# A change to a kernel

A Trainium2 kernel in Tile. Each change is traced through the code before it is run; then its result is given, and at the end why.

## The inputs

From the reference program:

~~~python
D_MODEL = 1024
BATCH = 1
SEQ = 256
DEPTH = 2
HEAD_DIM = 64
ROT_DIM = HEAD_DIM // 4
ROPE_THETA = 500000.0
NORM_EPS = 1e-6
NEG_INF = -1e30
Q_BLOCK = 128
NSA_HEADS = 8
NSA_GROUPS = 2
NSA_HPG = NSA_HEADS // NSA_GROUPS
CMP_LEN = 32
CMP_STRIDE = 16
CMP_HIDDEN = 256
SLC_LEN = 64
SLC_TOPN = 8
WINDOW = 256
SB_HEADS = 8
GLA_HEADS = 4
GLA_DK = 64
GLA_DV = 128
GLA_RANK = 16
GLA_TAU = 16.0
GLA_CHUNK = 64
FOX_HEADS = 8
BRANCH_WIDTH = 512
N_BRANCH = 4
D_FF = 4 * D_MODEL
NSA_QW = NSA_HEADS * HEAD_DIM
NSA_KVW = NSA_GROUPS * HEAD_DIM
SB_W = SB_HEADS * HEAD_DIM
FOX_W = FOX_HEADS * HEAD_DIM
SPLITS = (NSA_QW, NSA_KVW, NSA_KVW, NSA_KVW, NSA_KVW, NSA_KVW, NSA_KVW, NSA_HEADS * 3,
          SB_W, SB_W, SB_W,
          GLA_HEADS * GLA_DK, GLA_HEADS * GLA_DK, GLA_HEADS * GLA_DV, GLA_RANK, GLA_HEADS * GLA_DV,
          FOX_W, FOX_W, FOX_W, FOX_HEADS,
          N_BRANCH * D_MODEL)
D_IN = sum(SPLITS)
GRID_W = 64
CTX_LEN = 256
N_MIXERS = 2
GQA_HEADS = 16
def setup_inputs(seed=0):
    out = dict(first_inputs(seed))
    for name, value in second_inputs(seed + 1).items():
        if name != "x":
            out[name + "_2"] = value
    return out
def setup_inputs(seed=0):
    import zlib
    import numpy as np
    out = dict(_drawn_inputs(seed))
    spreads = {}
    factors = {'b_gate': 8.0,
     'nsa_cmp_pos_k': 8.0,
     'nsa_cmp_pos_v': 2.741,
     'gla_b_alpha': 3.336,
     'gla_norm': 6.631,
     'fox_b_f': 2.712,
     'norm_final': 2.959,
     'ctx_2': 3.538,
     'gqa_q_norm_2': 8.0,
     'gqa_k_norm_2': 8.0,
     'mla_q_norm_2': 8.0,
     'mla_kv_norm_2': 8.0}
    for name, (base, spread) in spreads.items():
        noise = np.random.default_rng([zlib.crc32(name.encode()), seed]).standard_normal(out[name].shape)
        drawn = base * np.exp(spread * noise) if base else spread * noise
        out[name] = jnp.asarray(drawn.astype(out[name].dtype))
    for name, factor in factors.items():
        out[name] = (out[name] * factor).astype(out[name].dtype)
    return out
~~~

## The kernel

This version passes the check below. Parts that the changes do not touch are left out, as marked.

~~~python
import numpy as np
import concourse.bacc as _bacc
import concourse.bass as bass
import concourse.tile as tile
from concourse import mybir
F32 = mybir.dt.float32
F32R = mybir.dt.float32r
I32 = mybir.dt.int32
U8 = mybir.dt.uint8
AF = mybir.ActivationFunctionType
OP = mybir.AluOpType
PSUM = bass.MemoryType.PSUM
D = 1024
T = 256
# ... lines 15 to 23 left out
def _cols(w, kt, cw):
    k, n = w.shape
    a = w.reshape(k // (kt * 128), kt, 128, n // cw, cw).transpose(3, 0, 2, 1, 4)
    return np.ascontiguousarray(a).reshape(-1, 128, kt * cw)
# ... lines 28 to 48 left out
class Pack:
    def __init__(self):
        self.parts, self.at, self.n = [], {}, 0
    def add(self, name, a):
        a = np.asarray(a, np.float32).reshape(128, -1)
        self.at[name] = (self.n, self.n + a.shape[1])
        self.parts.append(a)
        self.n += a.shape[1]
    def array(self):
        return np.ascontiguousarray(np.concatenate(self.parts, axis=1))
def _consts1():
# ... lines 60 to 77 left out
    cm = np.zeros((128, 2, 16))
# ... lines 79 to 91 left out
    fx = np.zeros((128, 8))
# ... lines 93 to 96 left out
    sel = np.zeros((128, 32))
    for q in range(4):
        sel[q * 32 + np.arange(32), np.arange(32)] = 1.0
    c.add("sel", sel)
    inv = np.zeros((128, 1))
    f = np.array(500000.0, np.float32) ** (-np.arange(0, 16, 2, dtype=np.float32) / np.float32(16))
# ... lines 103 to 107 left out
def _gla_w():
    w = np.zeros((128, 9, 128), np.float32)
    j = np.arange(128)[:, None]
    t = np.arange(128)[None, :]
    w[:, 0] = (j > t)
    w[:, 8] = (j <= t)
    for li in range(1, 8):
# ... lines 115 to 118 left out
        w[:, li] = np.where(right, (j > m) & (j <= t), (j > t) & (j <= m))
    return np.ascontiguousarray((w / 16.0).reshape(128, 9 * 128))
def _gla_mask():
    m = np.zeros((128, 8, 128), np.float32)
    s = np.arange(128)[:, None]
    t = np.arange(128)[None, :]
# ... lines 125 to 129 left out
def _rot_pairs(rows, half):
    rt = np.zeros((128, 128))
    for r in rows:
        for d in range(half):
            rt[r + d + half, r + d] = -1.0
            rt[r + d, r + d + half] = 1.0
    return rt
def _grid(rot_dim):
    rows = T // 64
    row = np.repeat(np.arange(rows, dtype=np.float32), 64)
    col = np.tile(np.arange(64, dtype=np.float32), rows)
    ax = rot_dim // 2
    inv = np.array(10000.0, np.float32) ** (-np.arange(0, ax, 2, dtype=np.float32) / np.float32(ax))
    ang = np.concatenate([np.tile((row[:, None] * inv[None, :]).T, (2, 1)), np.tile((col[:, None] * inv[None, :]).T, (2, 1))])
    return np.cos(ang), np.sin(ang)
def _consts2():
    c = Pack()
    cg, sg = _grid(64)
    c.add("rotg", _rot_pairs([0, 32, 64, 96], 16))
# ... lines 149 to 160 stand in the diff
    c.add("bones", bo)
    return c
def host_block2(a, r):
    r["ctxT"] = np.ascontiguousarray(a["ctx_2"][0].T.reshape(8, 128, T).transpose(1, 0, 2)).reshape(128, 8 * T)
    for l in range(L):
        r[f"wada{l}"] = _cols(a["w_ada_2"][l], 1, 1024)
        r[f"w1m{l}"] = _cols(a["mlp_w1_2"][l], 8, 128)
    r["w2m0"] = _cols(a["mlp_w2_2"][0], 8, 128)
    r["w2m1"] = _cols(a["mlp_w2_2"][1], 1, 1024)
    heads = [h for m in range(2) for j in range(4) for h in (2 * m * 4 + j, (2 * m + 1) * 4 + j)]
    qc = np.concatenate([np.arange(h * 64, h * 64 + 64) for h in heads])
    w = a["gqa_w_qkv_2"][0]
    r["wqk"] = _cols(np.concatenate([w[:, 1024:1280], w[:, qc]], axis=1), 8, 128)
# ... lines 174 to 186 stand in the diff
    r["wuv"] = _cols(np.ascontiguousarray(w[:, :, 64:]).reshape(256, 1024), 2, 512)
    r["wom"] = _cols(a["mla_w_o_2"][0], 8, 128)
    v = Pack()
    v.add("cc", np.stack([a["c_2"][0], a["c_ctx_2"]], axis=1).reshape(8, 128, 2).transpose(1, 0, 2))
    for l in range(L):
        v.add(f"bada{l}", _pvec(a["b_ada_2"][l]))
        for j in range(2):
            v.add(f"lng{l}{j}", _pvec(a["ln_g_2"][l, j]))
            v.add(f"lnb{l}{j}", _pvec(a["ln_b_2"][l, j]))
    v.add("qn", np.tile(a["gqa_q_norm_2"][0], 2))
    v.add("kn", np.tile(a["gqa_k_norm_2"][0], 2))
    v.add("mqn", _pvec(a["mla_q_norm_2"][0]))
    v.add("mkn", _pvec(a["mla_kv_norm_2"][0]))
    r["vec2"] = v.array()
    c = _consts2()
    r["cst2"] = c.array()
    return {"vec2": v.at, "cst2": c.at}
def host_arrays(a):
# ... lines 205 to 207 left out
    r["pos"] = np.ascontiguousarray(np.broadcast_to(a["positions"], (128, T)))
    perm = _fm_perm()
    tm = np.concatenate([np.arange(s, e) for s, e in TM_COLS])
    nsa_rows = np.concatenate([np.arange(h * 64, h * 64 + 64) for i in range(4) for h in (i, i + 4)])
    at = None
    for l in range(L):
        w = a["w_in"][l]
        r[f"wtm{l}"] = _cols(w[:, tm], 2, TM_W)
        wp = w[:, perm]
        r[f"win{l}"] = np.concatenate([
            _cols(wp[:, j * 256:j * 256 + 256], *((4, 256) if j in TM_CHUNKS else (8, 128))) for j in range(wp.shape[1] // 256)])
        br = []
        for n in BR_ORDER:
# ... lines 221 to 223 left out
            br.append(_cols(b, 4, 256))
        r[f"wbr{l}"] = np.concatenate(br)
        r[f"wout{l}"] = _cols(a["w_out"][l], 8, 128)
        r[f"wff1{l}"] = _cols(a["w_ff1"][l], 8, 128)
        r[f"wff2{l}"] = _cols(a["w_ff2"][l], 1, 1024)
        r[f"wc1{l}"] = np.concatenate([
            _cols(a["nsa_cmp_wk1"][l], 4, 256), _cols(a["nsa_cmp_wv1"][l], 4, 256)])
# ... lines 231 to 233 left out
        v.add("bgate", _pvec(np.concatenate([a["b_gate"][l][n * 1024:(n + 1) * 1024] for n in BR_ORDER])))
        v.add("gnorm", _pvec(a["gla_norm"][l]))
        v.add("bf", np.broadcast_to(a["fox_b_f"][l], (128, 8)))
        pe = np.stack([a["nsa_cmp_pos_k"][l], a["nsa_cmp_pos_v"][l]])
        pe = pe.reshape(2, 16, 2, 64).transpose(3, 0, 2, 1)
        v.add("pe", np.concatenate([pe, pe]))
        w2 = np.stack([a["nsa_cmp_wk2"][l], a["nsa_cmp_wv2"][l]])
        v.add("w2", w2.reshape(2, 2, 128, 64).transpose(2, 0, 1, 3))
        r[f"vec{l}"] = v.array()
        at = v.at
        r[f"wal{l}"] = np.concatenate([a["gla_w_alpha"][l], a["gla_b_alpha"][l][None]]).astype(np.float32)
    c = _consts1()
    r["cst"] = c.array()
# ... lines 247 to 252 left out
class Prog:
    def __init__(self, nc, tc, aps, at, dbg=None):
        self.nc, self.tc, self.i, self.at = nc, tc, aps, at
# ... lines 256 to 259 left out
    def act(self, out, in_, func=AF.Copy, bias=0.0, scale=1.0, accum=None):
        if accum is not None:
            return self.nc.scalar.activation(out, in_, func, bias=bias, scale=scale, accum_out=accum)
        return self.nc.scalar.activation(out, in_, func, bias=bias, scale=scale)
    def tt(self, out, a, b, op):
        return self.nc.vector.tensor_tensor(out=out, in0=a, in1=b, op=op)
    def ts(self, out, a, s1, op0, s2=None, op1=None):
        if op1 is None:
            return self.nc.vector.tensor_scalar(out=out, in0=a, scalar1=s1, scalar2=None, op0=op0)
        return self.nc.vector.tensor_scalar(out=out, in0=a, scalar1=s1, scalar2=s2, op0=op0, op1=op1)
    def stt(self, out, a, s, b, op0, op1):
        return self.nc.vector.scalar_tensor_tensor(out=out, in0=a, scalar=s, in1=b, op0=op0, op1=op1)
    def mm(self, out, lhsT, rhs, start=True, stop=True):
        return self.nc.tensor.matmul(out, lhsT, rhs, start=start, stop=stop, skip_group_check=True)
    def tp(self, out, in_):
        n = in_.shape[0]
        return self.nc.tensor.transpose(out, in_, self.ident[:n, :n])
    def mm3(self, out, lh, ll, rh, rl, start, stop):
        self.mm(out, lh, rh, start, False)
        self.mm(out, lh, rl, False, False)
        self.mm(out, ll, rh, False, stop)
    def load(self, ap, kt, cw):
        raw = self.rawp.tile([128, 1024], F32, tag="raw", name="raw")
        self.nc.sync.dma_start(raw[:, :kt * cw], ap)
        return raw[:, :kt * cw].rearrange("p (k c) -> p k c", k=kt)
    def split(self, v):
        _, a, b = v.shape
        hi = self.hip.tile([128, 1024], F32R, tag="hi", name="hi")
        lo = self.lop.tile([128, 1024], F32R, tag="lo", name="lo")
        h = hi[:, :a * b].rearrange("p (k c) -> p k c", k=a)
        q = lo[:, :a * b].rearrange("p (k c) -> p k c", k=a)
        self.act(h, v)
        self.tt(q, v, h.bitcast(F32), OP.subtract)
        return h, q
    def gtile(self):
        return self.psp.tile([128, 2, 256], F32, tag="g", name="g", bufs=3)
    def fm8(self, src, j, xh, xl):
        ps = self.gtile()
# ... lines 298 to 303 left out
        ps = self.gtile()
# ... lines 305 to 312 left out
        return self.bp.tile(shape, dt, tag="A", name=name, bufs=self.nA)
    def y8(self, shape, dt=F32, name="y"):
        return self.bp.tile(shape, dt, tag="Y", name=name, bufs=self.nY)
    def small(self, shape, name="sm", dt=F32, tag="small", bufs=12):
        return self.scp.tile(shape, dt, tag=tag, name=name, bufs=bufs)
    def rsq(self, ps, n, scale):
        t = self.small([128, n], "rsq_in", tag="rsqi", bufs=2)
        self.ts(t[:], ps, scale, OP.mult, EPS, OP.add)
        r = self.small([128, n], "rsq", tag="rsqo", bufs=3)
        self.nc.gpsimd.tensor_tensor(out=r[:], in0=t[:], in1=self.neghalf[:, 0:1].broadcast_to([128, n]), op=OP.pow)
        return r
# ... lines 324 to 342 left out
        at = self.at["cst"]
# ... lines 344 to 353 left out
    def rope_tables(self):
# ... lines 355 to 372 left out
        for _ in range(3):
# ... lines 374 to 378 left out
        src = ang
        for p in parts:
            self.stt(r, kh, -float(p), src[:], OP.mult, OP.add)
            self.stt(r, k, -float(p), r, OP.mult, OP.add)
            src = r
# ... lines 384 to 386 left out
        self.act(k, r, AF.Sin, scale=0.5)
        self.tt(k, k, k, OP.mult)
        self.ts(self.cos[:], k, -2.0, OP.mult, 1.0, OP.add)
    def layer1(self, l):
# ... lines 391 to 398 left out
        I = self.i
# ... lines 400 to 402 left out
        col = self.psp.tile([128, 512], F32, tag="o", name="ncol", bufs=1)
# ... lines 404 to 406 left out
        rb = self.bp.tile([128, T], F32, tag="rb", name="rb", bufs=1)
# ... lines 408 to 438 left out
        hb = self.scp.tile([128, 32], F32, tag="hb", name="hb", bufs=1)
        self.ts(hb[:], v("bgate"), 0.5, OP.mult)
        def branch(bi, y):
# ... lines 442 to 450 left out
            for j in range(2):
                for e in range(2):
# ... lines 453 to 462 left out
                    else:
                        tmp = self.scp.tile([128, 2, T], F32, tag="tmp", name="tmp", bufs=2)
# ... lines 465 to 472 left out
        ps = self.fm8(win, C_GLQ, xh, xl)
# ... lines 474 to 477 left out
        ps = self.fm8(win, C_GLK, xh, xl)
# ... lines 479 to 493 left out
        ps = self.fm8(win, C_KCVC, xh, xl)
        self.tt(kcv[:], ps[:], rbb, OP.mult)
        kcbd, vbt = self.compress(l, kcv, v)
        kbd = self.a4([128, 2, 2, T], name="kbd")
# ... lines 498 to 536 left out
        col = self.psp.tile([128, 512], F32, tag="o", name="fcol", bufs=1)
# ... lines 538 to 542 left out
        r2b = self.bp.tile([128, T], F32, tag="rb", name="r2b", bufs=1)
# ... lines 544 to 549 left out
            t = self.scp.tile([128, 2, T], F32, tag="tmp", name="relu", bufs=2)
# ... lines 551 to 573 left out
            t = self.scp.tile([128, 2, T], F32, tag="tmp", name="ffo", bufs=2)
# ... lines 575 to 582 left out
    def sumsq(self, x, kt, col):
        sq = []
        for k in range(0, kt, 2):
            q = self.scp.tile([128, 2, T], F32, tag="sq", name="sq", bufs=2)
# ... lines 587 to 600 left out
        self.act(tmp, tmp, AF.Exp, scale=-1.0)
        self.act(tmp, tmp, AF.Ln, bias=1.0)
        self.stt(out, u, 0.0, tmp, OP.min, OP.subtract)
    def gla_decay(self, l, tm):
        nc = self.nc
        ps = self.psp.tile([128, 512], F32, tag="t", name="alr_ps", bufs=2)
# ... lines 607 to 613 left out
        ps = self.psp.tile([128, 2, T], F32, tag="t", name="la_ps", bufs=2)
        for t in range(2):
            self.mm(ps[:, t, :], alr[:, t * 128:t * 128 + 128], wal[:])
        tmp = self.scp.tile([128, 2, T], F32, tag="tmp", name="latmp", bufs=2)
        la = self.scp.tile([128, 2, T], F32, tag="tmp", name="la", bufs=2)
        self.log_sigmoid(la[:], ps[:], tmp[:])
        hl = self.a4([128, 2, 2, T], F32R, name="lahl")
# ... lines 621 to 623 left out
    def fox_decay(self, l, tm, bf):
# ... lines 625 to 627 left out
        tmp = self.small([128, 2, 8], "foxt", tag="foxf", bufs=2)
# ... lines 629 to 633 left out
        ps = self.psp.tile([128, 512], F32, tag="t", name="fc_ps", bufs=2)
# ... lines 635 to 706 left out
    def gla_attn(self, l, glq, glk, glv, glg, la_h, la_l, gn):
# ... lines 708 to 753 left out
        for pr in range(2):
# ... lines 755 to 759 left out
            sq = self.scp.tile([128, 2, T], F32, tag="sq", name="glsq", bufs=2)
            self.act(sq[:], o[:], AF.Square)
            col = self.psp.tile([128, 512], F32, tag="s", name="glcol", bufs=2)
# ... lines 763 to 768 left out
            tmp = self.scp.tile([128, 2, T], F32, tag="tmp", name="gltmp", bufs=2)
            self.tt(tmp[:], o[:], sg[:, 2 * pr:2 * pr + 2, :], OP.mult)
            self.tt(tmp[:], tmp[:], rbp[:], OP.mult)
            s2 = slice(2 * pr, 2 * pr + 2)
# ... lines 773 to 776 left out
    def compress(self, l, kcv, v):
# ... lines 778 to 783 left out
        for kv in range(2):
            for g in range(2):
                gs = slice(g * 64, g * 64 + 64)
                for par in range(2):
                    src = kcv[gs, kv, :]
# ... lines 789 to 791 left out
        hs = self.scp.tile([128, 2, 256], F32, tag="tmp", name="hsb", bufs=2)
# ... lines 793 to 801 left out
        ps = self.psp.tile([128, 128], F32, tag="t", name="hps", bufs=2)
# ... lines 803 to 822 left out
        ps = self.psp.tile([128, 128], F32, tag="t", name="kps", bufs=2)
# ... lines 824 to 838 left out
        ps = self.psp.tile([128, 64], F32, tag="t", name="vps", bufs=2)
# ... lines 840 to 845 left out
    def rope(self, ps, cosr, sinr, dst, bd):
        raw = self.scp.tile([128, 2, T], F32, tag="sq", name="rraw", bufs=2)
# ... lines 848 to 852 left out
        b = self.scp.tile([128, 2, T], F32, tag="tmp", name="rb2", bufs=2)
# ... lines 854 to 861 left out
    def attn_pair(self, q, kbd, vcol, o, gate=None, bias=None, start=False, stop=False):
        nc = self.nc
        mask = self.c("mask").rearrange("p (a b) -> p a b", a=2)
        Ps = []
        for t in range(2):
            nk = 128 * (t + 1)
# ... lines 868 to 872 left out
            P = self.scp.tile([128, 2, 256], F32, tag="P", name="P", bufs=2)
            st = self.small([128, 6], "st", tag="st", bufs=4)
# ... lines 875 to 901 left out
    def nsa_attn(self, l, nq, kbd, kcbd, vbt, tm):
# ... lines 903 to 909 left out
        ps = self.psp.tile([128, 2, 2, 4, 16], F32, tag="s", name="scps", bufs=2)
# ... lines 911 to 913 left out
        P = self.scp.tile([128, 2, 8, 16], F32, tag="P", name="cP", bufs=2)
        mx = self.small([128, 2, 8], "cmx", tag="cmx", bufs=2)
        pv = ps[:].rearrange("p t g i c -> p t (g i) c")
        for t in range(2):
            cm = c("cmask")[:, t * 16:t * 16 + 16].unsqueeze(1).broadcast_to([128, 8, 16])
# ... lines 919 to 923 left out
        self.act(P3, P3, AF.Exp, scale=0.125)
        sm = self.small([128, 16], "csm", tag="cmx", bufs=2)
# ... lines 926 to 931 left out
        tp = self.psp.tile([128, 256], F32, tag="t", name="cpt", bufs=2)
# ... lines 933 to 957 left out
    def block1(self, layers=L):
        nc, tc = self.nc, self.tc
        with tc.tile_pool(name="blk1", bufs=1) as bp, tc.tile_pool(name="scr1", bufs=2) as scp:
# ... lines 961 to 979 left out
    def ada_init(self):
# ... lines 981 to 984 left out
        self.v2 = lambda k: vec[:, self.at["vec2"][k][0]:self.at["vec2"][k][1]]
        cc = self.v2("cc").rearrange("p (k v) -> p k v", v=2)
        self.sc = self.cp.tile([128, 8, 32], F32, name="silu_c")
# ... lines 988 to 995 left out
    def ada(self, l, r):
        ba = self.v2(f"bada{l}").rearrange("p (r g j) -> p r g j", r=3, g=4)
        mod = self.modt[l]
        ps = self.psp.tile([128, 512], F32, tag="o", name="adaps", bufs=1)
# ... lines 1000 to 1004 left out
        row = self.scp.tile([128, 512], F32, tag="tmp", name="adarow", bufs=2)
        self.act(row[:], ps[:])
        tp = self.psp.tile([128, 4, 4, 32], F32, tag="o", name="adatp", bufs=1)
        for j in range(4):
            self.tp(tp[:, j].rearrange("p a b -> p (a b)"), row[:, j * 128:j * 128 + 128])
        for vv in range(2):
            self.tt(mod[:, r, :, :, vv], tp[:, :, :, vv].rearrange("p j g -> p g j"), ba[:, r], OP.add)
        if r != 1:
            a = 8 if r == 0 else 32
            m = self.mod[l][:, a:a + 8, :]
            self.ts(m, m, 1.0, OP.add)
# ... lines 1016 to 1019 left out
    def w16(self, dt=F32R, name="w16"):
        return self.bp.tile([128, 8, 512], dt, tag="H", name=name, bufs=2)
    def modulate(self, X, sc, sh, hh, hl, toks):
        for k in range(8):
            for vv, s in toks:
                t = self.scp.tile([128, T], F32, tag="mo", name="mo", bufs=3)
                self.act(hh[:, k, s], X[:, k, s], AF.Identity, scale=sc[:, k, vv:vv + 1], bias=sh[:, k, vv:vv + 1])
                self.ts(t[:], X[:, k, s], sc[:, k, vv:vv + 1], OP.mult, sh[:, k, vv:vv + 1], OP.add)
                self.tt(hl[:, k, s], t[:], hh[:, k, s].bitcast(F32), OP.subtract)
    def layer_norm(self, X, toks, g, b, sc=None, sh=None, hh=None, hl=None):
# ... lines 1030 to 1033 left out
        col = self.psp.tile([128, 512], F32, tag="t", name="lncol", bufs=2)
        for k in range(8):
            for t in range(n):
                self.mm(col[:, t:t + 1], X[:, k, lo + t * 128:lo + t * 128 + 128], self.ones, k == 0 and t == 0, k == 7)
        mu = self.small([128, 4], "mu", tag="mu", bufs=2)
        self.ts(mu[:, :n], col[:, :n], 1.0 / D, OP.mult)
        mb = self.psp.tile([128, 512], F32, tag="s", name="mb", bufs=2)
        self.bcast(mb, mu[:, :n])
        col = self.psp.tile([128, 512], F32, tag="t", name="lnvar", bufs=2)
        for k in range(8):
            self.tt(X[:, k, full], X[:, k, full], mb[:, :n * 128], OP.subtract)
            q = self.scp.tile([128, 512], F32, tag="sq", name="lnsq", bufs=2)
            self.act(q[:, :n * 128], X[:, k, full], AF.Square)
            for t in range(n):
                self.mm(col[:, t:t + 1], q[:, t * 128:t * 128 + 128], self.ones, k == 0 and t == 0, k == 7)
        r = self.rsq(col[:, :n], n, 1.0 / D)
        rb = self.psp.tile([128, 512], F32, tag="s", name="lnrb", bufs=2)
        self.bcast(rb, r[:])
        if sc is not None:
            A = self.small([128, 8, 2], "lnA", tag="lnA", bufs=2)
            B = self.small([128, 8, 2], "lnB", tag="lnA", bufs=2)
            self.tt(A[:], sc, g.unsqueeze(2).broadcast_to([128, 8, 2]), OP.mult)
            self.tt(B[:], sc, b.unsqueeze(2).broadcast_to([128, 8, 2]), OP.mult)
            self.tt(B[:], B[:], sh, OP.add)
        for k in range(8):
            self.tt(X[:, k, full], X[:, k, full], rb[:, :n * 128], OP.mult)
            if sc is not None:
                for vv, s in toks:
                    t = self.scp.tile([128, T], F32, tag="mo", name="mo", bufs=3)
                    self.act(hh[:, k, s], X[:, k, s], AF.Identity, scale=A[:, k, vv:vv + 1], bias=B[:, k, vv:vv + 1])
                    self.ts(t[:], X[:, k, s], A[:, k, vv:vv + 1], OP.mult, B[:, k, vv:vv + 1], OP.add)
                    self.tt(hl[:, k, s], t[:], hh[:, k, s].bitcast(F32), OP.subtract)
            self.ts(X[:, k, full], X[:, k, full], g[:, k:k + 1], OP.mult, b[:, k:k + 1], OP.add)
    def fmu(self, src, kt, hh, hl, s=slice(0, 512)):
        n = s.stop - s.start
        ps = self.psp.tile([128, 512], F32, tag="g", name="gu", bufs=3)
        h, q = self.split(self.load(src, kt, 128))
# ... lines 1071 to 1077 stand in the diff
        self.act(qg[:], ps[:], AF.Identity, scale=gain)
        sq = self.scp.tile([128, 512], F32, tag="sq", name="hsq", bufs=2)
# ... lines 1080 to 1145 stand in the diff
            ps = self.psp.tile([128, 2, 256], F32, tag="g", name="vps2", bufs=3)
            for e in range(2):
                t = 2 * t2 + e
                s = slice(t * 128, t * 128 + 128)
                for k in range(8):
# ... lines 1151 to 1187 stand in the diff
    def prescale(self, X, s):
        for k in range(0, 8, 2):
            self.ts(X[:, k:k + 2, s], X[:, k:k + 2, s], ALPHA, OP.mult)
    def hidden(self, ps, n):
        t = self.scp.tile([128, 512], F32, tag="tmp", name="relu2", bufs=2)
        hid = self.bp.tile([128, 2, 512], F32R, tag="A2", name="hid2", bufs=self.nA2)
        self.act(t[:, :n], ps[:, :n], AF.Relu)
        self.tt(t[:, :n], t[:, :n], t[:, :n], OP.mult)
        self.act(hid[:, 0, :n], t[:, :n])
        self.tt(hid[:, 1, :n], t[:, :n], hid[:, 0, :n].bitcast(F32), OP.subtract)
        return hid
    def mlp512(self, X, hh, hl, mod, toks):
        ada = self.ada_steps([(1, 0), (1, 1), (1, 2)])
        for qd in range(4):
            hid = []
            for j in range(8):
                hid.append(self.hidden(self.fmu(self.i["w1m0"][qd * 8 + j], 8, hh, hl), 512))
                next(ada, None)
            for f in range(8):
                ps = self.psp.tile([128, 512], F32, tag="g", name="m2", bufs=3)
                h, q = self.split(self.load(self.i["w2m0"][f * 4 + qd], 8, 128))
                for k in range(8):
                    self.mm3(ps[:], h[:, k, :], q[:, k, :], hid[k][:, 0, :], hid[k][:, 1, :], k == 0, k == 7)
                for vv, u in toks:
                    self.stt(X[:, f, u], ps[:, u], mod[:, 40 + f, vv:vv + 1], X[:, f, u], OP.mult, OP.add)
    def mlp256(self, X, hh, hl, mod, s):
        acc = [self.psp.tile([128, 2, T], F32, tag=("s" if j < 2 else "t"), name="acc2", bufs=2) for j in range(4)]
        hids = []
        for j in range(34):
            if j < 32:
                hids.append(self.hidden(self.fmu(self.i["w1m1"][j], 8, hh, hl, s), T))
            if j >= 2:
                i, hid = j - 2, hids[j - 2]
                h, q = self.split(self.load(self.i["w2m1"][i], 1, 1024))
                for f in range(8):
                    w = slice(f * 128, f * 128 + 128)
                    self.mm3(acc[f // 2][:, f % 2, :], h[:, 0, w], q[:, 0, w], hid[:, 0, :T], hid[:, 1, :T],
# ... lines 1225 to 1227 left out
    def rms_cols(self, raw, kt, n, gain, width, name):
        col = self.psp.tile([128, 512], F32, tag="t", name="rcol", bufs=2)
        g = self.bp.tile([128, kt, n], F32, tag="A2", name="rg", bufs=self.nA2)
        for k in range(kt):
            ps = raw(k)
            self.act(g[:, k, :], ps, AF.Identity, scale=gain[:, k:k + 1])
            sq = self.scp.tile([128, 512], F32, tag="sq", name="rsq2", bufs=2)
            self.act(sq[:, :n], ps, AF.Square)
            for t in range(n // 128):
                self.mm(col[:, t:t + 1], sq[:, t * 128:t * 128 + 128], self.ones, k == 0 and t == 0, k == kt - 1)
        r = self.rsq(col[:, :n // 128], n // 128, 1.0 / width)
        rb = self.psp.tile([128, 512], F32, tag="s", name="rrb", bufs=2)
        self.bcast(rb, r[:])
        hh = self.bp.tile([128, kt, n], F32R, tag="A2", name=name + "h", bufs=self.nA2)
        hl = self.bp.tile([128, kt, n], F32R, tag="A2", name=name + "l", bufs=self.nA2)
        for k in range(kt):
            self.tt(g[:, k, :], g[:, k, :], rb[:, :n], OP.mult)
            self.act(hh[:, k, :], g[:, k, :])
            self.tt(hl[:, k, :], g[:, k, :], hh[:, k, :].bitcast(F32), OP.subtract)
        return hh, hl
    def mla(self, X, hh, hl, mod):
        nc = self.nc
        c = self.c2
# ... lines 1251 to 1268 stand in the diff
            h, q = self.split(self.load(self.i["wuv"][j], 2, 512))
            for t in range(4):
                s = slice(t * 128, t * 128 + 128)
                ps = self.psp.tile([128, 512], F32, tag="g", name="vmp", bufs=3)
# ... lines 1273 to 1322 stand in the diff
            gf = self.gfin
            col = self.psp.tile([128, 512], F32, tag="o", name="fncol", bufs=1)
            with tc.tile_pool(name="scr12", bufs=2) as scp:
                self.scp = scp
                self.sumsq(self.x, 8, col)
                r = self.rsq(col[:, 0:2], 2, 1.0 / D)
                self.bcast(col[:, 128:384], r[:])
                for k in range(8):
                    self.stt(X[:, k, T:2 * T], self.x[:, k, :], gf[:, k:k + 1], col[:, 128:384], OP.mult, OP.mult)
            self.dbg("x2", X[:, :, T:2 * T])
            close_x()
            with tc.tile_pool(name="scr2", bufs=2) as scp:
                self.scp = scp
                self.block2_body(X)
    def block2_body(self, X):
            nc, v2 = self.nc, self.v2
            both = [(1, slice(0, T)), (0, slice(T, 2 * T))]
            lat = [(0, slice(T, 2 * T))]
            m = self.mod[0]
            hh, hl = self.w16(name="hh"), self.w16(name="hl")
            self.modulate(X, m[:, 8:16, :], m[:, 0:8, :], hh, hl, both)
            self.prescale(X, slice(0, 512))
            y = self.gqa(X, hh, hl, m)
            self.out_proj(X, y, "wog", m, 16, both)
            hh, hl = self.w16(name="hh"), self.w16(name="hl")
            self.layer_norm(X, both, v2("lng00"), v2("lnb00"), m[:, 32:40, :], m[:, 24:32, :], hh, hl)
            self.prescale(X, slice(0, 512))
            self.mlp512(X, hh, hl, m, both)
            n = self.mod[1]
            hh, hl = self.w16(name="hh"), self.w16(name="hl")
            self.layer_norm(X, both, v2("lng01"), v2("lnb01"), n[:, 8:16, :], n[:, 0:8, :], hh, hl)
            self.dbg("xl1", X[:])
            self.prescale(X, slice(T, 2 * T))
            y = self.mla(X, hh, hl, n)
            self.out_proj1(X, y, n)
            hh, hl = self.w16(name="hh"), self.w16(name="hl")
            self.layer_norm(X, lat, v2("lng10"), v2("lnb10"), n[:, 32:40, :], n[:, 24:32, :], hh, hl)
            self.prescale(X, slice(T, 2 * T))
            self.mlp256(X, hh, hl, n, slice(T, 2 * T))
            self.layer_norm(X, lat, v2("lng11"), v2("lnb11"))
# ... lines 1363 to 1369 stand in the diff
    aps = {k: nc.dram_tensor(k, a.shape, mybir.dt.from_np(a.dtype), kind="ExternalInput").ap() for k, a in arrays.items()}
    out = nc.dram_tensor("out_0_dram", out_shape, F32, kind="ExternalOutput").ap()
    with tile.TileContext(nc) as tc:
        p = Prog(nc, tc, aps, at, dbg)
        p.out = out
        with tc.tile_pool(name="const", bufs=1) as cp, tc.tile_pool(name="raw", bufs=5) as rawp, \
                tc.tile_pool(name="hi", bufs=4) as hip, tc.tile_pool(name="lo", bufs=4) as lop, \
                tc.tile_pool(name="psum", bufs=2, space=PSUM) as psp:
            p.cp, p.rawp, p.hip, p.lop, p.psp = cp, rawp, hip, lop, psp
            xg = tc.tile_pool(name="xp", bufs=1, side="right")
            p.xp = xg.__enter__()
# ... lines 1381 to 1388 left out
def kernel(**inputs):
    from concourse.bass_utils import run_bass_kernel_spmd
    arrays, at = host_arrays(inputs)
# ... lines 1392 to 1394 left out
    return np.ascontiguousarray(o.transpose(2, 1, 0)).reshape(1, T, D)
~~~

## The check

Each version is built for the chip and then run in the instruction-level simulator with its race detector on. The run must end, and the outputs must be finite and agree with the reference within bounds. A version can fail by a data race, a semaphore race, a deadlock, NaN or inf, wrong values, a read of memory that it has not written, or a refusal by the build. The simulator fills memory that was never written with NaN and refuses most reads of bytes that still belong to an earlier tile. Tile gives a tile its slot at its first write; tiles of one tag take their slots in the order in which the code first writes them, while other ready work may be reordered; a deadlock over slots is found when the kernel is built.

## Change 1, to the kernel above

~~~diff
--- before.py
+++ after.py
@@ -149,12 +149,15 @@
     c.add("cosg", np.concatenate([cg, cg]))
     c.add("sing", np.concatenate([sg, sg]))
     cm, sm = _grid(32)
-    c.add("rotm", _rot_pairs([32, 48, 64, 80], 8))
+    sm = sm * np.where(np.arange(32) % 16 < 8, -1.0, 1.0)[:, None]
     ct, st = np.ones((128, 2, T)), np.zeros((128, 2, T))
-    ct[64:96, 0], st[64:96, 0] = cm, sm
-    ct[32:64, 1], st[32:64, 1] = cm, sm
+    ct[64:96, 0], ct[96:128, 0], st[96:128, 0] = cm, 0.0, sm
+    ct[32:64, 1], ct[0:32, 1], st[0:32, 1] = cm, 0.0, sm
     c.add("cosm", ct)
     c.add("sinm", st)
+    kp = np.zeros((128, 1))
+    kp[32:96] = 1.0
+    c.add("kpm", kp)
     bo = np.zeros((128, 2))
     bo[:64, 0] = 1.0
     bo[64:, 1] = 1.0
@@ -174,13 +177,14 @@
     r["wv"] = _cols(w[:, 1280:1536], 4, 256)
     r["wog"] = _cols(a["gqa_w_o_2"][0][qc], 8, 128)
     w = a["mla_w_in_2"][0]
-    z = lambda k, n: np.zeros((k, n), np.float32)
     pe = w[:, 640:672]
-    r["wmin"] = _cols(np.concatenate([w[:, 384:640], z(D, 32), pe, pe, z(D, 32), w[:, :384]], axis=1), 8, 128)
+    sw = np.array([16 * (d // 16) + (d % 16 + 8) % 16 for d in range(32)])
+    r["wmin"] = _cols(np.concatenate([w[:, 384:640], pe[:, sw], pe, pe, pe[:, sw], w[:, :384]], axis=1), 8, 128)
     w = a["mla_w_uq_2"][0].reshape(384, 16, 96)
     cols = []
     for h in range(16):
-        cols += [w[:, h], z(384, 32)] if h % 2 == 0 else [z(384, 32), w[:, h, 64:], w[:, h, :64]]
+        p = w[:, h, 64:]
+        cols += [w[:, h], p[:, sw]] if h % 2 == 0 else [p[:, sw], p, w[:, h, :64]]
     r["wuq"] = _cols(np.concatenate(cols, axis=1), 3, 256)
     w = a["mla_w_ukv_2"][0].reshape(256, 16, 128)
     r["wuk"] = _cols(np.ascontiguousarray(w[:, :, :64]).reshape(256, 1024), 2, 512)
@@ -1071,7 +1075,7 @@
         for k in range(kt):
             self.mm3(ps[:, :n], h[:, k, :], q[:, k, :], hh[:, k, s], hl[:, k, s], k == 0, k == kt - 1)
         return ps
-    def head_norm(self, ps, gain, dst, rope):
+    def head_norm(self, ps, gain, dst):
         nc = self.nc
         c = self.c2
         qg = self.scp.tile([128, 512], F32, tag="qg", name="qg", bufs=2)
@@ -1080,66 +1084,78 @@
         self.act(sq[:], ps[:], AF.Square)
         col = self.psp.tile([128, 512], F32, tag="t", name="hcol", bufs=2)
         for t in range(4):
-            self.mm(col[:, 2 * t:2 * t + 2], sq[:, t * 128:t * 128 + 128], c("bones"))
-        r = self.rsq(col[:, 0:8], 8, 1.0 / 64)
+            self.mm(col[:, T + 2 * t:T + 2 * t + 2], sq[:, t * 128:t * 128 + 128], c("bones"))
+        self.mm(col[:, 0:T], c("rotg"), qg[:, T:2 * T])
+        r = self.rsq(col[:, T:T + 8], 8, 1.0 / 64)
         rx = self.scp.tile([128, 8, 64], F32, tag="rx", name="rx", bufs=1)
         nc.vector.tensor_copy(rx[:], r[:].unsqueeze(2).broadcast_to([128, 8, 64]))
+        a = self.scp.tile([128, T], F32, tag="ha", name="ha", bufs=2)
+        b = self.scp.tile([128, T], F32, tag="ha", name="hb", bufs=2)
+        nc.gpsimd.tensor_tensor(out=a[:], in0=qg[:, T:2 * T], in1=c("cosg"), op=OP.mult)
+        self.tt(b[:], col[:, 0:T], c("sing"), OP.mult)
+        self.tt(qg[:, T:2 * T], a[:], b[:], OP.add)
         rb = self.psp.tile([128, 512], F32, tag="s", name="hrb", bufs=2)
         for t in range(4):
             self.mm(rb[:, t * 128:t * 128 + 128], rx[:, 2 * t:2 * t + 2, :].rearrange("p a b -> p (a b)"), self.ident)
-        rp = self.psp.tile([128, T], F32, tag="t", name="hrp", bufs=2)
-        self.mm(rp[:], c("rotg"), qg[:, T:2 * T])
-        a = self.scp.tile([128, T], F32, tag="ha", name="ha", bufs=2)
-        b = self.scp.tile([128, T], F32, tag="ha", name="hb", bufs=2)
-        nc.gpsimd.tensor_tensor(out=a[:], in0=qg[:, T:2 * T], in1=c("cosg"), op=OP.mult)
-        self.tt(b[:], rp[:], c("sing"), OP.mult)
-        self.tt(qg[:, T:2 * T], a[:], b[:], OP.add)
-        dst(qg, rb)
-    def softmax_rows(self, S, P, nk, scale, st):
-        nc = self.nc
+        self.tt(qg[:], qg[:], rb[:], OP.mult)
+        dst(qg)
+    def attn_rows(self, S, nk, scale, vcol, o, first, yps):
+        nc = self.nc
+        P = self.scp.tile([128, 2, 512], F32, tag="P", name="P2", bufs=3)
+        st = self.small([128, 6], "st2", tag="st", bufs=4)
         for g in range(2):
             nc.vector.tensor_reduce(out=st[:, g:g + 1], in_=S[g], axis=mybir.AxisListType.X, op=OP.max)
         self.ts(st[:, 2:4], st[:, 0:2], -scale, OP.mult)
         for g in range(2):
             self.act(P[:, g, :nk], S[g], AF.Exp, bias=st[:, 2 + g:3 + g], scale=scale, accum=st[:, 4 + g:5 + g])
         nc.vector.reciprocal(st[:, 4:6], st[:, 4:6])
-        for g in range(2):
-            self.ts(P[:, g, :nk], P[:, g, :nk], st[:, 4 + g:5 + g], OP.mult)
-    def attn2(self, scores, nk, scale, vcol, y, yi, ys):
-        Ps = []
-        for t in range(2):
-            S = scores(t)
-            P = self.scp.tile([128, 2, 512], F32, tag="P", name="P2", bufs=3)
-            st = self.small([128, 6], "st2", tag="st", bufs=4)
-            self.softmax_rows(S, P, nk, scale, st)
-            Ps.append(P)
-        o = self.psp.tile([128, T], F32, tag="o", name="o2", bufs=1)
-        n = nk // 128
-        for kt in range(n):
-            tp = self.psp.tile([128, 2, T], F32, tag="g", name="pt2", bufs=3)
-            for g in range(2):
-                for t in range(2):
-                    self.tp(tp[:, g, t * 128:t * 128 + 128], Ps[t][:, g, kt * 128:kt * 128 + 128])
-            pt = self.scp.tile([128, 2, T], F32, tag="pt", name="pt2s", bufs=3)
-            if kt % 2 == 0:
+        n = nk // 256
+        for hf in range(n):
+            tp = self.psp.tile([128, 2, 2, 128], F32, tag="g", name="pt2", bufs=3)
+            for k in range(2):
+                for g in range(2):
+                    kt = 2 * hf + k
+                    self.tp(tp[:, k, g, :], P[:, g, kt * 128:kt * 128 + 128])
+            pt = self.scp.tile([128, 2, 2, 128], F32, tag="pt", name="pt2s", bufs=2)
+            if hf % 2 == 0:
                 self.act(pt[:], tp[:])
             else:
-                self.nc.vector.tensor_copy(pt[:], tp[:])
-            for g in range(2):
-                self.mm(o[g * 64:g * 64 + 64, :], vcol(kt, g), pt[:, g, :], kt == 0, kt == n - 1)
-        self.act(y[0][:, yi, ys], o[:])
-        self.tt(y[1][:, yi, ys], o[:], y[0][:, yi, ys].bitcast(F32), OP.subtract)
+                nc.vector.tensor_copy(pt[:], tp[:])
+            for k in range(2):
+                for g in range(2):
+                    kt = 2 * hf + k
+                    self.mm(o[:, g, :], pt[:, k, g, :], vcol(kt, g), first and kt == 0 and g == 0, kt == 2 * n - 1)
+        on = self.scp.tile([128, 2, 64], F32, tag="on", name="on", bufs=1)
+        self.tt(on[:], o, st[:, 4:6].unsqueeze(2).broadcast_to([128, 2, 64]), OP.mult)
+        self.tp(yps, on[:].rearrange("p a b -> p (a b)"))
+    def y_parts(self, yps, y):
+        self.act(y[:, 0, :], yps)
+        self.tt(y[:, 1, :], yps, y[:, 0, :].bitcast(F32), OP.subtract)
+        return y
     def gqa(self, X, hh, hl, mod):
-        nc = self.nc
-        kbd = [self.bp.tile([128, 2, 512], F32, tag="A2", name=f"kbd{m}", bufs=self.nA2) for m in range(2)]
         rows = (slice(0, 64), slice(64, 128))
+        kd = [self.bp.tile([128, 2, 512], F32R, tag="A2", name=f"kd{m}", bufs=self.nA2) for m in range(2)]
+        kl = self.bp.tile([128, 2, 512], F32R, tag="A2", name="kl", bufs=self.nA2)
+        def k_tile(m):
+            def dk(x):
+                for g in range(2):
+                    a, b = rows[g], rows[1 - g]
+                    self.act(kd[m][a, g, :], x[a])
+                    self.tt(kl[a, m, :], x[a], kd[m][a, g, :].bitcast(F32), OP.subtract)
+                    self.act(kd[m][b, g, :], x[a])
+            return dk
+        def q_tile(i):
+            ps = self.fmu(self.i["wqk"][2 + i], 8, hh, hl)
+            q2 = self.bp.tile([128, 2, 512], F32R, tag="q2", name="q2", bufs=3)
+            def dq(x):
+                for g in range(2):
+                    a, b = rows[g], rows[1 - g]
+                    self.act(q2[a, g, :], x[a])
+                    self.tt(q2[b, g, :], x[a], q2[a, g, :].bitcast(F32), OP.subtract)
+            self.head_norm(ps, self.v2("qn"), dq)
+            return q2
         for m in range(2):
-            nc.gpsimd.memset(kbd[m][:], 0.0)
-            ps = self.fmu(self.i["wqk"][m], 8, hh, hl)
-            def dk(qg, rb, m=m):
-                for h, s in enumerate(rows):
-                    self.tt(kbd[m][s, h, :], qg[s], rb[s, :], OP.mult)
-            self.head_norm(ps, self.v2("kn"), dk, True)
+            self.head_norm(self.fmu(self.i["wqk"][m], 8, hh, hl), self.v2("kn"), k_tile(m))
         v = self.bp.tile([128, 4, T], F32, tag="A2", name="v2", bufs=self.nA2)
         parts = [self.split(self.load(self.i["wv"][e], 4, 256)) for e in range(2)]
         for t2 in range(2):
@@ -1151,37 +1167,44 @@
                     h, q = parts[k // 4]
                     self.mm3(ps[:, e, :], hh[:, k, s], hl[:, k, s], h[:, k % 4, :], q[:, k % 4, :], k == 0, k == 7)
             self.act(v[:, 2 * t2:2 * t2 + 2, :], ps[:])
-        q = []
+        def attend(i, q2):
+            m = i // 4
+            def vcol(kt, g):
+                return v[:, kt, (2 * m + g) * 64:(2 * m + g) * 64 + 64]
+            def qk(out, g, s, nk):
+                self.mm(out, q2[:, g, s], kd[m][:, g, :nk], True, False)
+                self.mm(out, q2[rows[g], g, s], kl[rows[g], m, :nk], False, True)
+            o = self.psp.tile([128, 4, 2, 64], F32, tag="o", name="o2", bufs=1)
+            yps = self.psp.tile([128, 512], F32, tag="g", name="yps", bufs=3)
+            for t in range(4):
+                s = slice(t * 128, t * 128 + 128)
+                if t < 2:
+                    ps = self.psp.tile([128, 2, 256], F32, tag=("s", "t")[t], name="scx", bufs=2)
+                    S = [ps[:, g, :] for g in range(2)]
+                else:
+                    S = [self.psp.tile([128, 512], F32, tag=("s", "t")[g], name="sl", bufs=2)[:] for g in range(2)]
+                nk = 256 if t < 2 else 512
+                for g in range(2):
+                    qk(S[g], g, s, nk)
+                self.attn_rows(S, nk, 0.125, vcol, o[:, t], t == 0, yps[:, s])
+            return self.y_parts(yps[:], self.bp.tile([128, 2, 512], F32R, tag="A2", name="yhl", bufs=self.nA2))
+        q = [q_tile(0), q_tile(1)]
+        y = []
         for i in range(8):
-            ps = self.fmu(self.i["wqk"][2 + i], 8, hh, hl)
-            qt = self.bp.tile([128, 512], F32, tag="q2", name="q2", bufs=8)
-            def dq(qg, rb, qt=qt):
-                self.tt(qt[:], qg[:], rb[:], OP.mult)
-            self.head_norm(ps, self.v2("qn"), dq, True)
-            q.append(qt)
-        y = [self.w16(name="yhi"), self.w16(name="ylo")]
-        for i in range(8):
-            m = i // 4
-            def vcol(kt, g, m=m):
-                return v[:, kt, (2 * m + g) * 64:(2 * m + g) * 64 + 64]
-            def s_lat(t, i=i, m=m):
-                r = []
-                for g in range(2):
-                    ps = self.psp.tile([128, 512], F32, tag=("s", "t")[g], name="sl", bufs=2)
-                    self.mm(ps[:], q[i][:, T + t * 128:T + t * 128 + 128], kbd[m][:, g, :])
-                    r.append(ps[:])
-                return r
-            def s_ctx(t, i=i, m=m):
-                ps = self.psp.tile([128, 2, 256], F32, tag=("s", "t")[t], name="scx", bufs=2)
-                self.mm(ps[:], q[i][:, t * 128:t * 128 + 128], kbd[m][:, :, 0:256])
-                return [ps[:, 0, :], ps[:, 1, :]]
-            self.attn2(s_lat, 512, 0.125, vcol, y, i, slice(T, 2 * T))
-            self.attn2(s_ctx, 256, 0.125, vcol, y, i, slice(0, T))
+            y.append(attend(i, q[i]))
+            if i + 2 < 8:
+                q.append(q_tile(i + 2))
         return y
+    def proj_y(self, src, y, n):
+        ps = self.psp.tile([128, 512], F32, tag="g", name="py", bufs=3)
+        h, q = self.split(self.load(src, 8, 128))
+        for k in range(8):
+            self.mm3(ps[:, :n], h[:, k, :], q[:, k, :], y[k][:, 0, :n], y[k][:, 1, :n], k == 0, k == 7)
+        return ps
     def out_proj(self, X, y, w, mod, gi, toks):
         s = slice(toks[0][1].start, toks[-1][1].stop)
         for f in range(8):
-            ps = self.fmu(self.i[w][f], 8, y[0], y[1], s)
+            ps = self.proj_y(self.i[w][f], y, s.stop - s.start)
             for vv, u in toks:
                 self.stt(X[:, f, u], ps[:, u.start - s.start:u.stop - s.start], mod[:, gi + f, vv:vv + 1], X[:, f, u],
                          OP.mult, OP.add)
@@ -1251,18 +1274,26 @@
         wm = self.i["wmin"]
         lat = slice(T, 2 * T)
         kvh, kvl = self.rms_cols(lambda k: self.fmu(wm[k], 8, hh, hl)[:], 2, 512, self.v2("mkn"), 256, "kv")
+        cosm = c("cosm").rearrange("p (a b) -> p a b", a=2)
+        sinm = c("sinm").rearrange("p (a b) -> p a b", a=2)
+        pe = ((slice(64, 96), slice(96, 128)), (slice(32, 64), slice(0, 32)))
+        half = (slice(0, 64), slice(64, 128))
+        def rotate(dst, src, e, t):
+            a, b = pe[e]
+            self.tt(t[a], src[b], sinm[b, e, :], OP.mult)
+            self.tt(dst[a], dst[a], t[a], OP.add)
         ps = self.fmu(wm[2], 8, hh, hl)
         kp = self.bp.tile([128, 512], F32, name="kp")
-        self.act(kp[:], ps[:])
-        rp = self.psp.tile([128, T], F32, tag="t", name="kprp", bufs=2)
-        self.mm(rp[:], c("rotm"), kp[:, lat])
-        cosm = c("cosm").rearrange("p (a b) -> p a b", a=2)
-        sinm = c("sinm").rearrange("p (a b) -> p a b", a=2)
+        self.act(kp[:, 0:T], ps[:, 0:T], AF.Identity, scale=c("kpm"))
         t = self.scp.tile([128, T], F32, tag="ha", name="kpt", bufs=2)
-        for e, s in ((1, slice(0, 64)), (0, slice(64, 128))):
-            self.tt(t[s], rp[s], sinm[s, e, :], OP.mult)
-            self.tt(kp[s, lat], kp[s, lat], cosm[s, e, :], OP.mult)
-            self.tt(kp[s, lat], kp[s, lat], t[s], OP.add)
+        for e in range(2):
+            s = half[1 - e]
+            self.tt(kp[s, lat], ps[s, lat], cosm[s, e, :], OP.mult)
+            rotate(kp[:, lat], ps[:, lat], e, t)
+        K = [self.bp.tile([128, 2, 512], F32, tag="A2", name="Km", bufs=self.nA2) for _ in range(2)]
+        for k in K:
+            nc.gpsimd.tensor_copy(k[64:128, 0, :], kp[64:128, :])
+            nc.gpsimd.tensor_copy(k[0:64, 1, :], kp[0:64, :])
         cqh, cql = self.rms_cols(lambda k: self.fmu(wm[3 + k], 8, hh, hl, lat)[:, :T], 3, T, self.v2("mqn"), 384, "cq")
         v = [self.bp.tile([128, 1024], F32, tag="A2", name="vm", bufs=self.nA2) for _ in range(4)]
         for j in range(2):
@@ -1273,50 +1304,53 @@
                 for k in range(2):
                     self.mm3(ps[:], kvh[:, k, s], kvl[:, k, s], h[:, k, :], q[:, k, :], k == 0, k == 1)
                 self.act(v[t][:, j * 512:j * 512 + 512], ps[:])
-        y = [self.w16(name=f"ym{e}") for e in range(2)]
-        uk = None
-        for i in range(8):
+        uk = [None]
+        def qk_tiles(i):
             if i % 4 == 0:
-                uk = self.split(self.load(self.i["wuk"][i // 4], 2, 512))
+                uk[0] = self.split(self.load(self.i["wuk"][i // 4], 2, 512))
             ps = self.psp.tile([128, 512], F32, tag="g", name="ukp", bufs=3)
             w = slice((i % 4) * 128, (i % 4) * 128 + 128)
             for k in range(2):
-                self.mm3(ps[:], uk[0][:, k, w], uk[1][:, k, w], kvh[:, k, :], kvl[:, k, :], k == 0, k == 1)
-            K = self.bp.tile([128, 2, 512], F32, tag="A2", name="Km", bufs=self.nA2)
-            self.act(K[0:64, 0, :], ps[0:64, :])
-            self.act(K[64:128, 1, :], ps[64:128, :])
-            nc.gpsimd.tensor_copy(K[64:128, 0, :], kp[64:128, :])
-            nc.gpsimd.tensor_copy(K[0:64, 1, :], kp[0:64, :])
+                self.mm3(ps[:], uk[0][0][:, k, w], uk[0][1][:, k, w], kvh[:, k, :], kvl[:, k, :], k == 0, k == 1)
+            Ki = K[i % 2]
+            self.act(Ki[0:64, 0, :], ps[0:64, :])
+            self.act(Ki[64:128, 1, :], ps[64:128, :])
             ps = self.psp.tile([128, 2, T], F32, tag="g", name="uqp", bufs=3)
             h, q = self.split(self.load(self.i["wuq"][i], 3, 256))
             for e in range(2):
                 w = slice(e * 128, e * 128 + 128)
                 for k in range(3):
                     self.mm3(ps[:, e, :], h[:, k, w], q[:, k, w], cqh[:, k, :], cql[:, k, :], k == 0, k == 2)
-            qr = self.scp.tile([128, 2, T], F32, tag="qg", name="qr", bufs=2)
-            self.act(qr[:], ps[:])
-            rp = self.psp.tile([128, 2, T], F32, tag="g", name="uqr", bufs=3)
-            self.mm(rp[:], c("rotm"), qr[:])
-            b = self.scp.tile([128, 2, T], F32, tag="tmp", name="qb", bufs=2)
-            self.tt(b[:], rp[:], sinm, OP.mult)
-            self.tt(qr[:], qr[:], cosm, OP.mult)
-            qm = self.bp.tile([128, 2, T], F32, tag="q2", name="qm", bufs=8)
-            self.tt(qm[:], qr[:], b[:], OP.add)
-            def sc(t, qm=qm, K=K):
-                r = []
+            qm = self.bp.tile([128, 2, T], F32, tag="q2", name="qm", bufs=3)
+            self.tt(qm[:], ps[:], cosm, OP.mult)
+            t = self.scp.tile([128, 2, T], F32, tag="tmp", name="qb", bufs=2)
+            for e in range(2):
+                rotate(qm[:, e, :], ps[:, e, :], e, t[:, e, :])
+            return qm
+        def attend(i, qm):
+            o = self.psp.tile([128, 4, 2, 64], F32, tag="o", name="om", bufs=1)
+            yps = self.psp.tile([128, 512], F32, tag="g", name="ymps", bufs=3)
+            for t in range(2):
+                s = slice(t * 128, t * 128 + 128)
+                S = [self.psp.tile([128, 512], F32, tag=("s", "t")[e], name="sm", bufs=2)[:] for e in range(2)]
                 for e in range(2):
-                    ps = self.psp.tile([128, 512], F32, tag=("s", "t")[e], name="sm", bufs=2)
-                    self.mm(ps[:], qm[:, e, t * 128:t * 128 + 128], K[:, e, :])
-                    r.append(ps[:])
-                return r
-            self.attn2(sc, 512, 96.0 ** -0.5, lambda kt, g, i=i: v[kt][:, (2 * i + g) * 64:(2 * i + g) * 64 + 64], y, i,
-                       slice(0, T))
+                    self.mm(S[e], qm[:, e, s], K[i % 2][:, e, :])
+                self.attn_rows(S, 512, 96.0 ** -0.5, lambda kt, g: v[kt][:, (2 * i + g) * 64:(2 * i + g) * 64 + 64],
+                               o[:, t], t == 0, yps[:, s])
+            return self.y_parts(yps[:, 0:T], yb[:, i])
+        yb = self.bp.tile([128, 8, 2, T], F32R, tag="H", name="ym", bufs=2)
+        y = []
+        q = [qk_tiles(0)]
+        for i in range(8):
+            if i + 1 < 8:
+                q.append(qk_tiles(i + 1))
+            y.append(attend(i, q[i]))
         return y
     def block2(self, close_x):
         nc, tc = self.nc, self.tc
         with tc.tile_pool(name="blk2", bufs=1) as bp:
             self.bp = bp
-            self.nA2 = 10
+            self.nA2 = 12
             self.setup2()
             X = bp.tile([128, 8, 512], F32, name="X2")
             nc.sync.dma_start(X[:, :, 0:T], self.i["ctxT"].rearrange("p (k t) -> p k t", k=8))
@@ -1363,7 +1397,7 @@
             nc.sync.dma_start(self.out.rearrange("p (k t) -> p k t", k=8), X[:, :, T:2 * T])
     def out_proj1(self, X, y, mod):
         for f in range(8):
-            ps = self.fmu(self.i["wom"][f], 8, y[0], y[1], slice(0, T))
+            ps = self.proj_y(self.i["wom"][f], y, T)
             self.stt(X[:, f, T:2 * T], ps[:, :T], mod[:, 16 + f, 0:1], X[:, f, T:2 * T], OP.mult, OP.add)
 def build(arrays, at, out_shape=(128, 8 * T), dbg=None, stage=None):
     nc = _bacc.Bacc("TRN2", target_bir_lowering=False, num_devices=1)
~~~

### Trace

1. Hunks in order.
- `_consts2`: `rotm` dropped, sign folded into `sm`, sine moved to partner rows, new `kpm`.
- `wmin`, `wuq`: zero columns replaced by swapped copies (`sw`); shapes unchanged.
- `head_norm`: rotation shares the bank of `col` (tag t); multiplies by `rb` itself.
- `attn_rows`, `y_parts`: PSUM tags g and o; `pt` bufs 2; new `on`.
- `gqa`: F32R `kd`, `kl` (A2), `q2` (bufs 3), two-matmul `qk`, eight `yhl` (A2).
- `proj_y` feeds `out_proj` and `out_proj1`.
- `mla`: `rotate`, two persistent `K`, one-ahead `qk_tiles`, `yb` (tag H).
- `nA2` 10 to 12.

2. Is the new rotary equal to the old? `_rot_pairs` gave out[d] = -x[d+8] and out[d+8] = x[d] per 16 rows. Now sw[0]=8, sw[8]=0, sw[31]=23, with sign -1 where `d % 16 < 8`: the same values. The `wmin` chunk is rows 0:32 swapped, 32:64 pe, 64:96 pe, 96:128 swapped. For e=0, `s` = 64:128 gives pe·cos on 64:96 and zero on 96:128 (`ct[96:128, 0]` = 0); `rotate` adds `src[96:128] * sinm[96:128, 0]`. For e=1 the rows are 32:64 and 0:32. `qm` follows the same layout, with cosine 1 on the non-rotary rows. Context columns take `kpm`, which is 1 on 32:96 only. `t[a]` is written before its only read, and `kp` is fully written before the GpSimd copies. The arithmetic matches.

3. `head_norm`: five `start=True` matmuls enter one bank, at columns 256..263 and 0..255. The Trainium skill, "PSUM — Partial Sum Buffer", states that a first matmul clears written-bits over the bank, not data. Nothing accumulates here, so `rsq` reads intact sums. The `rotg` matmul and the GpSimd multiply read `qg[:, T:2*T]` before its rewrite in code order, a dependence Tile tracks.

4. Scores. `q2[:, g]` holds hi on rows `a` and lo on rows `b`; `kd[m][:, g]` holds k-hi on both halves. The first matmul gives (qh+ql)·kh. The second adds qh·kl from `kl[rows[g], m]`, written in `dk` as `kl[a, m, :]`. Both operands start at partition 0 for g=0 and at 64 for g=1. Only ql·kl is dropped, as in `mm3`. All bytes of `kd`, `kl` and `q2` are written through F32R outputs.

5. Partition-shifted writes. `self.tt(q2[b, g, :], x[a], q2[a, g, :]...)` has both SBUF inputs starting at `a`. The Trainium skill, "VectorE: DVE Perf Modes", puts its refusal and its hang on differing input starts, and treats a different output quadrant only as a held instruction. In `rotate` the inputs are PSUM `src[b]` and SBUF `sinm[b]`, one PSUM input only. For the ScalarE copy `self.act(kd[m][b, g, :], x[a])` the Trainium skill does not say; starts 0 and 64 are quadrant-aligned. This remains a small build risk.

6. Do two row tiles write one bank together? For t=0 and t=1, `scx` [128, 2, 256] is one bank. The order is: 128-row g0 (start), rows 0:64 g0, 128-row g1 (start), rows 64:128 g1. The PSUM page warns that different row tiles of one tiling mode collide in a bank. Here a full-array matmul lies between the two 64-row ones and occupies both halves. The Trainium skill, "TensorE: Matmul & The Clock Gate", states that matmuls start and end in program order and ties concurrency to distinct row groups. Each adjacent pair shares rows, so the two half-array writes are not in flight together. The g1 start clears bits only after g0's group has ended. For t=2 and t=3 each g has its own tile (s, t), and the next trip's first matmul is full-array again.

7. Accumulation in `o` [128, 4, 2, 64], 512 fp32, one bank. Only t=0, kt=0, g=0 starts. The first matmul of g=1 at columns 64..127 finds clear bits and overwrites; kt=1 adds. At t=2 columns 256..383 are overwritten at kt=0 and added for kt=1..3; t=3 covers 384..511. All write 128 partitions on disjoint columns. Transposes go to tag g banks and leave these bits alone. Each `attend` restarts the bank. `on` scales by 1/sum per query partition, and its transpose puts head g on rows g·64, the former layout. t<2 is context against 256 keys, t≥2 latent against 512.

8. PSUM slots: g 3, s 2, t 2, o 1 make 8 banks, unchanged. In `attend`, `tp` of t=0 is written first, then `yps`, which is held to `y_parts`; later `tp` tiles rotate in the other two slots and free after the copy to `pt`. `gu` of the next `q_tile` follows the last `tp` in write order. Score tiles free after the Exp. No slot waits on later work.

9. SBUF slots. A2 in `gqa`: kd0, kd1, kl, v and eight `yhl` are 12, equal to `nA2`, so `yhl` of i=7 takes the last slot. `q2`: q0 and q1 live, q2 written after attend(0), at most 3 live. A2 in `mla`: rg, kvh, kvl, K, K, rg, cqh, cql, four `vm` are 12 at most. `yb` is 8·2·256·4 = 16 KiB, the H size, and takes a slot once the `cq` projections finish with `hh` and `hl`. `uk` holds one of four hi/lo slots over four trips.

10. `K` reuse. K[0] is written before the loop; trip 0 writes K[1], and attend(0) reads K[0]. Trip 1 writes K[0] for i=2 after that read, and attend(1) reads K[1]. Trip 7 writes nothing and reads K[1], written at trip 6. `uk[0]` is reloaded at i=4 after its last use at i=3. The rotary halves are never overwritten.

11. Space per partition: A2 +8192, q2 -4096 (3×4096 against 8×2048), pt -2048, on +512, `rotm` for `kpm` about -508 bytes; net about +2 KiB. The constant pool lines are left out, so the total cannot be formed.

12. Weighing. No printed line shows a certain fault. The riskiest new access is the 64-row matmul pair in the shared `scx` bank, closed by the full-array `self.mm(out, q2[:, g, s], kd[m][:, g, :nk], True, False)` between them. Next come the 2 KiB growth and the shifted ScalarE write. The forecast is a pass, with a bank-conflict report as the leading alternative.

Verdict before the run: it passes the check (chance of passing: 57 in 100).

### Result

The version failed with a data race.

~~~text
PsumBankConflict: PSUM bank conflict (core 0): PE WRITE(scx_13983) and the earlier PE WRITE(scx_13983) both use PSUM bank 4, partitions 0-31, and nothing orders them: the earlier instruction is PE instruction #9048 and engine PE is only synchronized with PE instructions through #9041. PSUM collision: two Tensor Engine matmuls from different row tiles (stationary operands at SBUF partitions 0 and 64, tiling mode 64x128) write the same PSUM bank quadrant (partitions 0-127 and 0-127) without ordering. The PE array runs different row tiles of one tiling mode concurrently; on trn2 this is NRT error 1004 (PSUM_COLLISION) at 4 or more fp32 columns per matmul and silently wrong sums at 1-2 columns.
Prior Instruction I-13985 :  PE Matmult out=[dt.float32@scx_13983_set:[[512, 128], [1, 256]]] in=[dt.float32r@kl_13586_set:[[1024, 64], [1, 256]], dt.float32r@q2_13859_set+128:[[1024, 64], [1, 128]]] start_tensor_calc=False stop_tensor_calc=True tile_size=(64, 128) tile_position=(0, 0) 
Current Instruction I-13987 :  PE Matmult out=[dt.float32@scx_13983_set+256:[[512, 128], [1, 256]]] in=[dt.float32r@kl_13586_set+65536:[[1024, 64], [1, 256]], dt.float32r@q2_13859_set+66176:[[1024, 64], [1, 128]]] start_tensor_calc=False stop_tensor_calc=True tile_size=(64, 128) tile_position=(64, 0) 
~~~

## Trying a fix

The message names two 64-row PE matmuls, I-13985 at tile position (0, 0) and I-13987 at (64, 0), both writing PSUM bank 4 through `scx_13983`, the second at column offset 256. They come from `self.mm(out, q2[rows[g], g, s], kl[rows[g], m, :nk], False, True)` with g=0 and g=1. For `t < 2` both `S[g]` are halves of one `scx` tile. The full-array matmul of g=1 lies between them in code order, but gives no wait: PE is synchronized only through #9041, before #9048. Step 6 judged that order sufficient, and it is not. The `scx` allocation combined with the added `kl` matmul sets the fault off. A repair must give each row tile its own bank, as `t >= 2` already does. That keeps the three-product scores. No other printed place pairs half-array matmuls in one bank.

~~~diff
--- before.py
+++ after.py
@@ -1179,10 +1179,6 @@
             for t in range(4):
                 s = slice(t * 128, t * 128 + 128)
-                if t < 2:
-                    ps = self.psp.tile([128, 2, 256], F32, tag=("s", "t")[t], name="scx", bufs=2)
-                    S = [ps[:, g, :] for g in range(2)]
-                else:
-                    S = [self.psp.tile([128, 512], F32, tag=("s", "t")[g], name="sl", bufs=2)[:] for g in range(2)]
                 nk = 256 if t < 2 else 512
+                S = [self.psp.tile([128, 512], F32, tag=("s", "t")[g], name="sl", bufs=2)[:, :nk] for g in range(2)]
                 for g in range(2):
                     qk(S[g], g, s, nk)
~~~

Every `S[g]` now owns a bank: g=0 under tag s with row tile 0, g=1 under tag t with row tile 64. A slot is reused only after the Exp has read it, so that reuse carries a wait. SBUF is untouched and PSUM stays at 8 banks. Each `t` takes one s and one t slot, as the latent blocks did, so a slot deadlock is unlikely. A later fault in `mla` or the values could still have been hidden. Chance of passing: 86 in 100.

The patched version passed the check.

The pass confirms that one bank per `g` removes the conflict, and shows no second fault behind it; the patched version was not run on a chip. The patch cures the fault and keeps the change. It gives up one thing: each context block now takes two score slots instead of one. A bank for each row tile was not the only possible repair, as the try has it: zero-padding `kl` to 128 rows per head, so that `qk` issues no half-array matmul, was another (not run), at the price of more space.

## Why change 1 failed

Different row tiles may not write one PSUM bank together, and software must order them. This is the warning of the PSUM page cited in step 6. The race detector does not take disjoint columns, queue order or a full-array matmul in between as that order. Before the change, one 128-row matmul on `kbd` filled `scx`.

The message gives an error on the chip if the two overlap. Whether the intervening matmul prevents the overlap there is not settled (not run).

The trace in hindsight. Step 6 found the exact pair and cited the warning, then closed it: "Each adjacent pair shares rows, so the two half-array writes are not in flight together." That is an inference from program order and row groups, and the step let a full-array matmul in between stand in for synchronisation.

The TensorE page that the step cites gives program order of starts and ends. It also says that one matmul's drain overlaps the next one's fill, so order is not exclusion. The warning puts the synchronisation on software.

The printed code showed both `S = [ps[:, g, :] for g in range(2)]` in one bank and `rows[g]` operands, with no wait between the two matmuls. Step 12 ranked this access as the riskiest but accepted the same matmul as the closing line. Steps 8 and 11 hold, and the shifted ScalarE write and the added space that step 12 feared both passed in the patched version.

To carry over. When a change adds matmuls on partial contraction rows that start at different partitions, check that different row tiles of one tiling mode write different PSUM banks or quadrants, or that a wait or an explicit drain, and not queue order alone, stands between their writes to one bank quadrant.
